# A two-layer transformer trunk with a linear and a sparse-attention mixer

A Trainium2 kernel in Tile, and a series of changes to it. Each change is traced through the code, then its result is given.

The kernel runs four feed-forward blocks around an even mixer and an odd mixer, on activations kept transposed in eight SBUF tiles `h[m]`. Weights stream in as the list `chunks`: a DMA fills a `wraw` tile, `w_split` makes a high part on A and a low part on V or G in two `whi` and two `wlo` slots, and `w_get` hands the parts out in list order to three-matmul products in `mm3`. The odd mixer rotates queries and keys, scores keys with a small index product, picks 128 keys per row with 24 paired rounds of `V.max` and `V.match_replace`, and turns the picks into a mask in `make_bias`. It then runs `scores`, `turn` and `values` per query block j and head group g, and `oo` projects the result back into `h`. All matmul results pass through eight PSUM banks of tag `ps`, and Tile derives the waits between engines from the accesses to each tile.

## The inputs

The reference program's inputs, by name, type and shape:

~~~text
x: float32 [1, 512, 1024]
positions: int32 [1, 512]
ffn1_norm: float32 [2, 1024]
ffn1_wi: float32 [2, 1024, 5632]
ffn1_wo: float32 [2, 2816, 1024]
mix_norm: float32 [2, 1024]
ffn2_norm: float32 [2, 1024]
ffn2_wi: float32 [2, 1024, 5632]
ffn2_wo: float32 [2, 2816, 1024]
even_w_in: float32 [1, 1024, 2064]
gla_gate_w: float32 [1, 16, 256]
gla_gate_b: float32 [1, 256]
gla_out_norm: float32 [1, 512]
pool_w: float32 [1, 4, 128, 128]
pool_scale: float32 [1, 512]
even_w_out: float32 [1, 1024, 1024]
odd_w_in: float32 [1, 1024, 1860]
odd_w_out: float32 [1, 1024, 1024]
final_norm: float32 [1024]
~~~

## The kernel

This version passes the check below. Parts that the changes do not touch are left out, as marked.

~~~python
import math
from contextlib import ExitStack
import numpy as np
import concourse.bass as bass
import concourse.tile as tile
from concourse import mybir
from concourse._compat import with_exitstack
F32 = mybir.dt.float32
F32R = mybir.dt.float32r
I32 = mybir.dt.int32
U8 = mybir.dt.uint8
AF = mybir.ActivationFunctionType
ALU = mybir.AluOpType
P = 128
S = 512
D = 1024
KD = D // P
DFF = 2816
NF = DFF // P
HF = NF // 2
WRAW = 2
EPS = 1e-6
NEG_FILL = -3.0e38
NEG_TAKEN = -3.4e38
NEG_BIAS = -1.0e30
LEVELS = (64, 32, 16, 8, 4, 2)
WINDOWS = (2, 4, 8, 16)
MAGIC = 12582912.0
def _parts(value, bits):
    out, r = [], value
    for b in bits:
        q = 2.0 ** (math.floor(math.log2(abs(r))) - b + 1)
        p = math.floor(r / q) * q if b < 24 else r
        out.append(float(np.float32(p)))
        r -= out[-1]
    return out
TWO_PI = 2.0 * math.pi
BIG = TWO_PI * 4096.0
BIG_PARTS = _parts(BIG, (7, 7, 8, 24))
PI_PARTS = _parts(TWO_PI, (10, 10, 24))
C_GAIN = {"f1_0": 0, "mix_0": 8, "f2_0": 16, "f1_1": 24, "mix_1": 32, "f2_1": 40, "fin": 48}
C_GB = 56
C_ON = 58
C_PS = 62
C_INVA = 66
C_INVI = 67
C_SGNA = 68
C_SGNI = 69
C_CNT = 70
NCST = 86
@with_exitstack
def trunk(ctx, tc, xT, pos, wi, wo, wev, walr, gw, pw, wevo, wod, wodx, wodo, cst, cident, cperm, cscan, clev, ccaus,
          out):
    nc = tc.nc
    V, A, G, T = nc.vector, nc.scalar, nc.gpsimd, nc.tensor
    ctx.enter_context(tc.manual_schedule())
    const = ctx.enter_context(tc.tile_pool(name="const", bufs=1))
    wpool = ctx.enter_context(tc.tile_pool(name="wpool", bufs=2))
    hgpool = ctx.enter_context(tc.tile_pool(name="hgpool", bufs=1))
    small = ctx.enter_context(tc.tile_pool(name="small", bufs=2))
    psum = ctx.enter_context(tc.tile_pool(name="psum", bufs=8, space=bass.MemoryType.PSUM))
    nps = [0]
    def bank(name="ps"):
        nps[0] += 1
        return psum.tile([P, S], F32, tag="ps", name=f"{name}{nps[0]}")
    chunks = []
    def ffn_chunks(i):
        for half in range(2):
            chunks.extend((wi[i, half * HF + f], V) for f in range(HF))
            chunks.extend((wo[i, half, c, :, 0:min(16, KD * HF - 16 * c) * P], V) for c in range(6))
    ffn_chunks(0)
    EVEN0 = len(chunks)
    chunks.append((walr, V))
    chunks.extend((wev[c], G if c else V) for c in range(8))
    chunks.extend((wevo[c], V if c > 1 else G) for c in range(4))
    ffn_chunks(1)
    ffn_chunks(2)
    chunks.append((wod[0], V))
    chunks.append((wodx, V))
    chunks.extend((wod[c], G) for c in (1, 6, 2, 3, 4, 5))
    chunks.extend((wodo[c], V if c > 1 else G) for c in range(4))
    ffn_chunks(3)
    halved = {1, EVEN0 + 1}
    raws, parts = {}, {}
    at = {"load": 0, "split": 0, "use": 0}
    def w_tile():
        c = at["load"]
        raws[c] = wpool.tile([P, 2048], F32, tag="wraw", name=f"wr{c}", bufs=WRAW)
        at["load"] += 1
        return raws[c]
    def w_load():
        if at["load"] < len(chunks):
            src = chunks[at["load"]][0]
            nc.sync.dma_start(w_tile()[:, 0:src.shape[-1]], src)
    def w_split(pieces=None, before=None):
        c = at["split"]
        if c >= len(chunks):
            return
        at["split"] += 1
        src, eng = chunks[c]
        hi = wpool.tile([P, 2048], F32R, tag="whi", name=f"wh{c}")
        lo = wpool.tile([P, 2048], F32R, tag="wlo", name=f"wl{c}")
        raw = raws.pop(c)
        parts[c] = (hi, lo)
        if pieces is None:
            n = src.shape[-1] // (2 if c in halved else 1)
            pieces = [(p, p + n) for p in range(0, src.shape[-1], n)]
        for n, (p0, p1) in enumerate(pieces):
            if before is not None:
                before(n)
            A.activation(hi[:, p0:p1], raw[:, p0:p1], AF.Copy)
            eng.tensor_tensor(lo[:, p0:p1], raw[:, p0:p1], hi[:, p0:p1], op=ALU.subtract)
        w_load()
    def w_get():
        at["use"] += 1
        return parts.pop(at["use"] - 1)
    def mm3(ps, st, mv, start, stop):
        T.matmul(ps, st[0], mv[0], start=start, stop=False)
        T.matmul(ps, st[0], mv[1], start=False, stop=False)
        T.matmul(ps, st[1], mv[0], start=False, stop=stop)
    def col(pair, a, b):
        return pair[0][:, a:b], pair[1][:, a:b]
    h = []
    for m in range(KD):
        h.append(const.tile([P, S], F32, name=f"h{m}"))
    hg = [None] * KD
    acc = const.tile([P, S], F32, name="acc")
    R = const.tile([P, S], F32, name="R")
    rcol = const.tile([P, 4], F32, name="rcol")
    cs = const.tile([P, NCST], F32, name="cs")
    ident = const.tile([P, P], F32, name="ident")
    ones = const.tile([P, 2], F32, name="ones")
    dummy = const.tile([P, 1], F32, name="dummy")
# ... lines 134 to 136 left out
    eps = const.tile([P, 1], F32, name="eps")
    G.memset(eps, EPS)
    def table(func):
        A.activation(dummy, dummy, func)
    def rsqrt_cols(dst, ms, n, name):
        m_ = small.tile([P, n], F32, tag="rs_m", name=f"{name}_m")
        V.tensor_scalar(m_, ms, EPS, None, op0=ALU.add)
        s_ = small.tile([P, n], F32, tag="rs_s", name=f"{name}_s")
        A.activation(s_, ms, AF.Sqrt, bias=eps)
        r_ = small.tile([P, n], F32, tag="rs_r", name=f"{name}_r")
        V.reciprocal(r_, s_)
        t_ = small.tile([P, n], F32, tag="rs_t", name=f"{name}_t")
        V.tensor_tensor(t_, r_, r_, op=ALU.mult)
        V.tensor_tensor(t_, t_, m_, op=ALU.mult)
        V.tensor_scalar(t_, t_, -0.5, 1.5, op0=ALU.mult, op1=ALU.add)
        V.tensor_tensor(dst, r_, t_, op=ALU.mult)
    def spread(ps, cols, js=range(4)):
        for j in js:
            T.matmul(ps[:, j * P:(j + 1) * P], cols[:, j:j + 1].to_broadcast([P, P]), ident,
                     start=True, stop=True)
    def post(m, gain):
        gc = cs[:, C_GAIN[gain] + m:C_GAIN[gain] + m + 1]
        hi = hgpool.tile([P, S], F32R, tag=f"hgh{m}", name=f"hgh{m}_{gain}")
        lo = hgpool.tile([P, S], F32R, tag=f"hgl{m}", name=f"hgl{m}_{gain}")
        A.activation(hi, h[m], AF.Copy, scale=gc)
        V.scalar_tensor_tensor(lo, h[m], gc, hi, op0=ALU.mult, op1=ALU.subtract)
        hg[m] = (hi, lo)
    def squares(m, eng=None, a=0, b=S):
        if m == 0:
            A.activation(acc[:, a:b], h[m][:, a:b], AF.Square)
        else:
            sq = small.tile([P, S], F32, tag="sq", name=f"sq{m}")
            A.activation(sq[:, a:b], h[m][:, a:b], AF.Square)
            (eng or G).tensor_tensor(acc[:, a:b], acc[:, a:b], sq[:, a:b], op=ALU.add)
    def norm_a(js=range(4), more=None):
        if more is not None:
            a, b = js[0] * P, js[-1] * P + P
            V.tensor_tensor(acc[:, a:b], acc[:, a:b], more[:, a:b], op=ALU.add)
        st = bank("st")
        for j in js:
            T.matmul(st[:, j:j + 1], acc[:, j * P:(j + 1) * P], ones[:, 0:1], start=True, stop=True)
        a, b = js[0], js[-1] + 1
        rsqrt_cols(rcol[:, a:b], st[:, a:b], b - a, "n")
    def norm_b():
        rb = bank("rb")
        spread(rb, rcol)
        A.activation(R, rb, AF.Copy)
    bg = []
    def bg_step():
        if bg:
            bg.pop(0)()
    def ffn(i, next_gain):
        with tc.tile_pool(name=f"ffn{i}", bufs=1) as fp, tc.tile_pool(name=f"ffnt{i}", bufs=3) as ft:
            def evac(f, gp, up):
                g1 = ft.tile([P, S], F32, tag="g1", name=f"g1_{f}")
                V.tensor_tensor(g1, gp, R, op=ALU.mult)
                A.activation(g1, g1, AF.Silu)
                u1 = ft.tile([P, S], F32, tag="u1", name=f"u1_{f}")
                V.tensor_tensor(u1, up, R, op=ALU.mult)
                V.tensor_tensor(u1, g1, u1, op=ALU.mult)
                hi = fp.tile([P, S], F32R, tag=f"acth{f % HF}", name=f"acth{f}")
                lo = fp.tile([P, S], F32R, tag=f"actl{f % HF}", name=f"actl{f}")
                A.activation(hi, u1, AF.Copy)
                V.tensor_tensor(lo, u1, hi, op=ALU.subtract)
                return hi, lo
            last_ffn = next_gain is None
            if last_ffn:
                y = ft.tile([P, KD, S], F32, tag="y", name="y", bufs=1)
            for half in range(2):
                act, waiting = [], []
                for f in range(half * HF, (half + 1) * HF):
                    w = w_get()
                    gp, up = bank("g"), bank("u")
                    order = [(k, s) for s in range(2) for k in range(KD)]
                    if f == 0:
                        order = [(k, s) for k in range(KD) for s in range(2)]
                    for n, (k, s) in enumerate(order):
                        if f == 1 and n == KD:
                            if i == 0:
                                norm_a()
                                table(AF.Silu)
                            else:
                                norm_b()
                        mm3((gp, up)[s], col(w, k * 256 + s * P, k * 256 + (s + 1) * P), hg[k], k == 0, k == KD - 1)
                    waiting.append((f, gp, up))
                    if f == 0:
                        if i > 0:
                            norm_a()
                            table(AF.Silu)
                    else:
                        if f == 1 and i == 0:
                            norm_b()
                        for x in waiting:
                            act.append(evac(*x))
                        waiting = []
                    w_split()
                    bg_step()
                    bg_step()
# ... lines 235 to 237 left out
                def out_block(ps, m, f, a, b):
                    n = m * HF + f
                    w = wcur[n // 16]
                    mm3(ps[:, a:b], col(w, (n % 16) * P, (n % 16 + 1) * P), (act[f][0][:, a:b], act[f][1][:, a:b]),
                        f == 0, f == HF - 1)
                wcur = {}
                last = half == 1 and next_gain is None
                for m in range(KD - 2 if last else KD):
                    ps = bank("o")
                    for f in range(HF):
                        n = m * HF + f
                        if n % 16 == 0:
                            wcur[n // 16] = w_get()
                        out_block(ps, m, f, 0, S)
                        if n % 16 == 15:
                            w_split()
                            bg_step()
                    V.scalar_tensor_tensor(h[m], ps, 0.5, h[m], op0=ALU.mult, op1=ALU.add)
                    if half == 1:
                        if next_gain is not None:
                            post(m, next_gain)
                        else:
                            A.activation(y[:, m, :], h[m], AF.Copy, scale=cs[:, C_GAIN["fin"] + m:C_GAIN["fin"] + m + 1])
                        squares(m, V if m == KD - 1 else G)
                    if m == KD - 1:
                        w_split()
                        bg_step()
                if last:
                    for c in (4, 5):
                        if c not in wcur:
                            wcur[c] = w_get()
                    pso = [bank("o"), bank("o")]
                    sq7 = small.tile([P, S], F32, tag="sq", name="sq7")
                    def piece(m, a, b, middle=None):
                        ps = pso[m - KD + 2]
                        for f in range(HF):
                            if f == 5 and middle is not None:
                                middle()
                            out_block(ps, m, f, a, b)
# ... lines 277 to 283 left out
                    def final(a, b, pool_m):
                        rb = bank("rb")
                        spread(rb, rcol, range(a // P, b // P))
                        A.activation(R[:, a:b], rb[:, a:b], AF.Copy)
                        for m in range(KD):
                            if m in pool_m:
                                G.tensor_tensor(y[:, m, a:b], y[:, m, a:b], R[:, a:b], op=ALU.mult)
                            else:
                                V.tensor_tensor(y[:, m, a:b], y[:, m, a:b], rb[:, a:b], op=ALU.mult)
                            if m % 4 == 3:
                                nc.sync.dma_start(out[:, m - 3:m + 1, a:b], y[:, m - 3:m + 1, a:b])
# ... lines 295 to 300 left out
    def proj(w, half, fill=()):
        ps = bank("pj")
        fill = list(fill)
        per = -(-len(fill) // KD)
        for k in range(KD):
            mm3(ps, col(w, k * 256 + half * P, k * 256 + (half + 1) * P), hg[k], k == 0, k == KD - 1)
            for x in fill[k * per:(k + 1) * per]:
                x()
        return ps
    def two_banks(name):
        return bank(name + "a"), bank(name + "b")
    def even_mixer():
        with tc.tile_pool(name="ev", bufs=1) as ev, tc.tile_pool(name="evt", bufs=2) as et:
            scan_m = ev.tile([P, S], F32, tag="scan_m", name="scan_m")
            nc.sync.dma_start(scan_m, cscan)
            lev_m = ev.tile([P, len(LEVELS) * 64], U8, name="lev_m")
            lev_f = et.tile([P, len(LEVELS) * 64], F32, tag="dk", name="lev_f")
            nc.sync.dma_start(lev_f, clev)
            gw_sb = ev.tile([16, 256], F32, name="gw_sb")
            nc.sync.dma_start(gw_sb, gw)
            pw_sb = ev.tile([P, 4 * P], F32, name="pw_sb")
            nc.sync.dma_start(pw_sb, pw)
            kb = []
            for i in range(3):
                t = ev.tile([P, 2 * S], F32, tag=f"kb{i}", name=f"kb{i}")
# ... lines 326 to 328 left out
            for i in range(2):
                t = ev.tile([P, 2 * S], F32, name=f"qb{i}")
# ... lines 331 to 333 left out
            heads2 = ev.tile([P, 2], F32, name="heads2")
# ... lines 335 to 337 left out
            alr = ev.tile([16, S], F32, tag="alr", name="alr")
            k_sb = ev.tile([P, 2 * S], F32, name="k_sb")
            q_sb = ev.tile([P, 2 * S], F32, name="q_sb")
            v_sb = ev.tile([P, 4 * S], F32, name="v_sb")
            b = ev.tile([P, 2 * S], F32, name="b")
            az = ev.tile([P, 2 * S], F32, tag="ke", name="az")
            mn = ev.tile([P, 2 * S], F32, tag="qe", name="mn")
            def half_(x, t):
                return x[:, t * S:(t + 1) * S]
# ... lines 347 to 382 left out
            SD = ev.tile([P, 16 * P], F32, name="SD")
            lev, dkq = {}, {}
            def lev_a(li):
                B = LEVELS[li]
# ... lines 387 to 389 left out
                dk = et.tile([P, 2 * S], F32, tag="dk", name=f"dk{li}")
# ... lines 391 to 397 left out
            def lev_b(li):
                B = LEVELS[li]
                hf = B // 2
                lo = lev[li]
                V.tensor_tensor(kb[li % 3].rearrange("p (n c) -> p n c", c=B)[:, :, 0:hf],
                                k_sb.rearrange("p (n c) -> p n c", c=B)[:, :, 0:hf], lo, op=ALU.mult)
                qv = qbuf[li % 2].rearrange("p (a h n c) -> p a h n c", a=8, h=2, c=hf)
                for hh in range(2):
                    r = slice(64 * hh, 64 * hh + 64)
                    V.tensor_tensor(qv[r, :, hh], q_sb[r].rearrange("p (a n c) -> p a n c", a=8, c=B)[:, :, :, hf:B],
                                    dkq[li][r].rearrange("p (a n c) -> p a n c", a=8, c=hf), op=ALU.mult)
            def lev_mm(li):
                pl = two_banks("lv")
                kt_, qt_ = kb[li % 3], qbuf[li % 2]
                lev[li] = pl
                def one(n):
                    T.matmul(pl[n // 4][:, (n % 4) * P:(n % 4 + 1) * P], kt_[:, n * P:(n + 1) * P], qt_[:, n * P:(n + 1) * P],
                             start=True, stop=True)
                return [lambda n=n: one(n) for n in range(8)]
            def lev_merge(li):
                B = LEVELS[li]
                hf = B // 2
                pl = lev[li]
                mk = lev_m[:, li * 64:(li + 1) * 64].rearrange("p (n c) -> p n c", c=hf)[:, None, :, :].to_broadcast(
                    [P, 8, P // B, hf])
                for t in range(2):
                    V.copy_predicated(
                        SD[:, t * 1024:(t + 1) * 1024].rearrange("p (a n c) -> p a n c", a=8, c=B)[:, :, :, hf:B],
                        mk, pl[t].rearrange("p (a n c) -> p a n c", a=8, c=hf))
            qk = ev.tile([P, 2 * S], F32, tag="ke", name="qk")
            pd = bank("dg")
            def diag():
                def one(n):
                    T.matmul(pd[:, 2 * n:2 * n + 2], qk[:, n * P:(n + 1) * P], heads2, start=True, stop=True)
                return [lambda n=n: one(n) for n in range(8)]
            def diag_merge():
                V.tensor_tensor(SD.rearrange("p (a c) -> p a c", c=P), ident[:, None, :].to_broadcast([P, 16, P]),
                                pd[:, 0:16, None].to_broadcast([P, 16, P]), op=ALU.mult)
# ... lines 436 to 438 left out
            def v_mm(w, kh, j, fill=()):
                per = -(-len(fill) // 4)
                for k in range(4):
                    mm3(pv[j], col(hg[kh * 4 + k], j * P, (j + 1) * P), col(w, k * S, (k + 1) * S),
                        kh == 0 and k == 0, kh == 1 and k == 3)
                    for x in fill[k * per:(k + 1) * per]:
                        x()
# ... lines 446 to 454 left out
            def v_out(j):
                A.activation(half_(v_sb, j), pv[j], AF.Copy, scale=rcol[:, j:j + 1])
# ... lines 457 to 477 left out
            def pool_mm(gi, wt, fill):
                return proj(wt, gi % 2, fill)
            def pool_a(gi, pu):
                up_ = et.tile([P, 16 + S], F32, tag="upad", name=f"upad{gi}")
                G.memset(up_[:, 0:16], 0.0)
                V.tensor_tensor(up_[:, 16:], pu, R, op=ALU.mult)
                return up_
            def pool_b(gi, up_):
                w = WINDOWS[gi]
                cur, sh = up_, 1
                while sh < w:
                    nx = et.tile([P, 16 + S], F32, tag=f"pool{sh in (1, 4)}", name=f"pl{gi}_{sh}", bufs=1)
# ... lines 490 to 492 left out
                pp = ev.tile([P, S], F32, tag=f"pp{gi}", name=f"pp{gi}")
# ... lines 494 to 506 left out
            aa = ev.tile([P, 32], F32, name="aa")
# ... lines 508 to 513 left out
            ae = ev.tile([P, 32], F32, name="ae")
# ... lines 515 to 517 left out
            ke = ev.tile([P, 2 * S], F32, tag="ke", name="ke")
            qe = ev.tile([P, 2 * S], F32, tag="qe", name="qe")
# ... lines 520 to 537 left out
            def near(hh, t, j):
                r = slice(64 * hh, 64 * hh + 64)
                T.matmul(p1[hh][0:64, t * 256 + j * 64:t * 256 + j * 64 + 64],
                         ke[r, t * S + 2 * j * 64:t * S + 2 * j * 64 + 64],
                         qe[r, t * S + (2 * j + 1) * 64:t * S + (2 * j + 2) * 64], start=True, stop=True)
            nears = [lambda hh=hh, t=t, j=j: near(hh, t, j) for hh in range(2) for t in range(2) for j in range(4)]
            sdv = SD.rearrange("p (a c) -> p a c", c=P)
            def near_out():
                for hh in range(2):
                    A.activation(sdv[0:64, hh:16:2, 64:128],
                                 p1[hh][0:64, :].rearrange("p (a c) -> p a c", c=64), AF.Copy)
# ... lines 549 to 551 left out
            for t in range(2):
                fk = ev.tile([P, 2 * S], F32, tag=f"kb{t}", name=f"far{t}")
# ... lines 554 to 569 left out
                def two(hh, j):
                    r = slice(64 * hh, 64 * hh + 64)
                    T.matmul(p2[hh][:, j * P:(j + 1) * P], far[("k2a", "k2b")[j], t][r], far[("q2a", "q2b")[j], t][r],
                             start=True, stop=True)
                def five(hh, j):
                    r = slice(64 * hh, 64 * hh + 64)
                    T.matmul(p5[hh][:, j * 256:(j + 1) * 256], far["k5", t][r, j * P:(j + 1) * P],
                             far["q5", t][r], start=True, stop=True)
                return [lambda x=x, hh=hh, j=j: x(hh, j) for x in (two, five) for hh in range(2) for j in range(2)]
            for hd in range(4):
# ... lines 580 to 584 left out
                sg = ev.tile([P, S], F32, name=f"sgate{hd}")
# ... lines 586 to 588 left out
                if hd % 2 == 1:
                    w_split()
            table(AF.Sqrt)
            SA, SB = [], []
            for a_ in range(4):
                SA.append(hgpool.tile([P, S], F32, tag=f"hgl{a_}", name=f"SA{a_}"))
                SB.append(hgpool.tile([P, 256], F32, tag=f"hgh{a_ + 4}", name=f"SB{a_}"))
            def far_out(t):
                p2, p5 = pf[t]
                for hh in range(2):
                    a_ = hh * 2 + t
                    A.activation(SA[a_][:, 0:128], p2[hh][:, 0:128], AF.Copy)
                    V.tensor_copy(SA[a_][:, 384:512], p2[hh][:, 128:256])
                    A.activation(SA[a_][:, 128:384], p5[hh][:, 0:256], AF.Copy)
                    V.tensor_copy(SB[a_], p5[hh][:, 256:512])
            far_out(0)
            for gi in range(4):
                pq = bank("pw")
                T.matmul(pq, pw_sb[:, gi * P:(gi + 1) * P], pps[gi], start=True, stop=True)
                sc = cs[:, C_PS + gi:C_PS + gi + 1]
                hi = ev.tile([P, S], F32R, tag=("alr", "scan_m", "mixph2", "mixph3")[gi], name=f"mixph{gi}")
                lo = ev.tile([P, S], F32R, tag=f"pp{gi}", name=f"mixpl{gi}")
                A.activation(hi, pq, AF.Copy, scale=sc)
                V.scalar_tensor_tensor(lo, pq, sc, hi, op0=ALU.mult, op1=ALU.subtract)
                pm.append((hi, lo))
            for x in far_mm(1):
# ... lines 615 to 618 left out
            def head(hd):
                hi = (hd % 2) * 2 + hd // 2
                po = bank("oh")
                def sd(j):
                    a_ = (hd // 2 * 4 + j) * 2 + hd % 2
                    return SD[:, a_ * P:(a_ + 1) * P]
                def vs(j):
                    return v_sb[:, j * S + hd * P:j * S + (hd + 1) * P]
                T.matmul(po[:, 128:512], vs(0), SA[hi][:, 0:384], start=True, stop=False)
                T.matmul(po[:, 0:128], vs(0), sd(0), start=False, stop=False)
                T.matmul(po[:, 256:512], vs(1), SB[hi], start=False, stop=False)
# ... lines 630 to 632 left out
                sq = small.tile([P, S], F32, tag="sq", name=f"osq{hd}")
                A.activation(sq, po, AF.Square)
                sqs.append(sq)
                V.scalar_tensor_tensor(sgs[hd], po, cs[:, C_ON + hd:C_ON + hd + 1], sgs[hd], op0=ALU.mult, op1=ALU.mult)
            def head_stat(hd):
                for j in range(4):
                    T.matmul(stat[:, hd * 4 + j:hd * 4 + j + 1], sqs[hd][:, j * P:(j + 1) * P], ones[:, 1:2],
                             start=True, stop=True)
            head(0)
            head(1)
# ... lines 643 to 648 left out
            def eo_pool(m):
                if m % 2 == 0:
                    wts[m // 2] = w_get()
                peo[m] = bank("eo")
                for n in range(4, 8):
                    c0 = (m % 2) * 1024 + n * P
                    mm3(peo[m], col(wts[m // 2], c0, c0 + P), pm[n - 4], n == 4, False)
            eo_pool(0)
            head_stat(3)
            orr = ev.tile([P, 16], F32, name="orr")
# ... lines 659 to 662 left out
            for hd in range(4):
# ... lines 664 to 666 left out
                hl = ev.tile([P, 2 * S], F32R, tag=("kb0", "kb1", "kb2", "ke")[hd], name=f"mixo{hd}")
# ... lines 668 to 671 left out
            for m in range(KD):
                if m > 3:
                    eo_pool(m)
                for n in range(4):
                    c0 = (m % 2) * 1024 + n * P
                    mm3(peo[m], col(wts[m // 2], c0, c0 + P), om[n], False, n == 3)
                V.tensor_tensor(h[m], peo[m], h[m], op=ALU.add)
                post(m, "f2_0")
                if m % 2 == 1:
                    w_split()
                squares(m, V if m == KD - 1 else G)
    tabs = {}
    def rope_tables(rp, rt):
        pi_ = rt.tile([P, S], I32, name="pos_i")
        nc.sync.dma_start(pi_, bass.AP(tensor=pos.tensor, offset=pos.offset, ap=[[0, P], [1, S]]))
        pf = rt.tile([P, S], F32, name="pos_f")
        bg.append(lambda: V.tensor_copy(pf, pi_))
        halfpi = rt.tile([P, 1], F32, name="halfpi")
        V.memset(halfpi, math.pi / 2)
        def one(nm, ci, cg):
            co = rp.tile([P, S], F32, tag=f"cos{nm}", name=f"cos{nm}")
            si = rp.tile([P, S], F32, tag=f"sin{nm}", name=f"sin{nm}")
            tabs[nm] = (co, si)
            r = rt.tile([P, S], F32, name=f"ang{nm}")
            n = rt.tile([P, S], F32, name=f"turn{nm}")
            s_ = rt.tile([P, S], F32, name=f"hs{nm}")
            bg.append(lambda: V.tensor_scalar(r, pf, cs[:, ci:ci + 1], None, op0=ALU.mult))
            def turns(unit):
                V.tensor_scalar(n, r, 1.0 / unit, MAGIC, op0=ALU.mult, op1=ALU.add)
                V.tensor_scalar(n, n, -MAGIC, None, op0=ALU.add)
            def less(c):
                V.scalar_tensor_tensor(r, n, -c, r, op0=ALU.mult, op1=ALU.add)
            for unit, pts in ((BIG, BIG_PARTS), (TWO_PI, PI_PARTS)):
                bg.append(lambda unit=unit: turns(unit))
                for c in pts:
                    bg.append(lambda c=c: less(c))
            def sines():
                A.activation(s_, r, AF.Sin, scale=0.5)
                A.activation(r, r, AF.Abs)
                A.activation(n, r, AF.Sin, scale=-0.5, bias=halfpi)
            bg.append(sines)
            def outs():
                V.scalar_tensor_tensor(si, n, cs[:, cg:cg + 1], s_, op0=ALU.mult, op1=ALU.mult)
                A.activation(s_, s_, AF.Square)
                V.tensor_scalar(co, s_, -2.0, 1.0, op0=ALU.mult, op1=ALU.add)
            bg.append(outs)
        one("i", C_INVI, C_SGNI)
        one("a", C_INVA, C_SGNA)
    def odd_mixer():
        with tc.tile_pool(name="od", bufs=1) as od, tc.tile_pool(name="odt", bufs=2) as ot:
            caus = od.tile([P, P], F32, name="caus")
            nc.sync.dma_start(caus, ccaus)
            qki = od.tile([P, 4 * S], F32, tag="x8", name="qki")
# ... lines 725 to 728 left out
            def tmp(tag, bufs, name):
                return ot.tile([P, S], F32, tag=tag, name=name, bufs=bufs)
            def part(ps, w, half, ks, width=256):
                for k in ks:
                    c0 = k * width + half * P
                    mm3(ps, col(w, c0, c0 + P), hg[k], k == 0, k == KD - 1)
            lo_k, hi_k = range(4), range(4, 8)
            wqi = w_get()
            pqi = [proj(wqi, 0)]
            norm_a()
            qx = [tmp("pr", 8, "qx0")]
            A.activation(qx[0], pqi[0], AF.Copy)
            pqi.append(proj(wqi, 1))
            qx.append(tmp("pr", 8, "qx1"))
            A.activation(qx[1], pqi[1], AF.Copy)
            w_split()
            pqs = [bank("qs")]
            T.matmul(pqs[0], perm[:, 0:P], qx[0], start=True, stop=True)
            norm_b()
            cosi, sini = tabs["i"]
# ... lines 749 to 751 left out
            G.tensor_tensor(sina, sina, R, op=ALU.mult)
            def rope_i(dst, x, xs):
                m2 = tmp("pth", 4, "m2")
                V.tensor_tensor(dst, x, cosi, op=ALU.mult)
                V.tensor_tensor(m2, xs, sini, op=ALU.mult)
                V.tensor_tensor(dst, dst, m2, op=ALU.add)
            wx = w_get()
            pki = bank("ki")
            part(pki, wx, 0, lo_k, P)
            pqs.append(bank("qs"))
            T.matmul(pqs[1], perm[:, 0:P], qx[1], start=True, stop=True)
            part(pki, wx, 0, hi_k, P)
            rope_i(qi[0], qx[0], pqs[0])
            rope_i(qi[1], qx[1], pqs[1])
            V.tensor_tensor(cosa, cosa, R, op=ALU.mult)
            kx = tmp("pr", 8, "kx")
            A.activation(kx[0:68], pki[0:68], AF.Copy)
            table(AF.Exp)
            w_split()
            sums = []
            def rope_sums(eng=G):
                for dst, xs in sums:
                    eng.tensor_tensor(dst, dst, xs, op=ALU.add)
                sums.clear()
            def rope_a(dst, ps):
                xs = tmp("pth", 4, "xs")
                A.activation(xs[0:64], ps[64:128], AF.Copy)
                A.activation(xs[64:128], ps[0:64], AF.Copy)
                V.tensor_tensor(dst, ps, cosa, op=ALU.mult)
                G.tensor_tensor(xs, xs, sina, op=ALU.mult)
                sums.append((dst, xs))
            kr, qr = [], []
            wt = w_get()
            pk0 = bank("pj")
            part(pk0, wt, 0, lo_k)
            pkd, pks = bank("kd"), bank("ks")
            T.matmul(pkd, perm[0:64, P:2 * P], kx[0:64], start=True, stop=True)
            T.matmul(pks, perm[0:64, 2 * P:3 * P], kx[0:64], start=True, stop=True)
            pwi = bank("wi")
            for j in range(4):
# ... lines 792 to 794 left out
            wiS = od.tile([P, 16], F32, name="wiS")
# ... lines 796 to 798 left out
            kr.append(rp.tile([P, S], F32, tag="cosi", name="kr0"))
            kr.append(rp.tile([P, S], F32, tag="sini", name="kr1"))
            rope_a(kr[0], pk0)
            isc = {}
            def index(j):
                n = (j + 1) * P
                sc = od.tile([P, n], F32, name=f"isc{j}")
                for hd in range(4):
                    r = slice(64 * (hd % 2), 64 * (hd % 2) + 64)
                    pl = bank("lg")
                    T.matmul(pl[:, 0:n], qi[hd // 2][r, j * P:(j + 1) * P], ki[r, 0:n], start=True, stop=True)
                    rl = tmp("pr", 8, f"rl{j}_{hd}")
                    A.activation(rl[:, 0:n], pl[:, 0:n], AF.Relu)
                    wc = wiS[:, j * 4 + hd:j * 4 + hd + 1]
                    if hd == 0:
                        V.tensor_scalar(sc, rl[:, 0:n], wc, 0.0, op0=ALU.mult, op1=ALU.add)
                    else:
                        V.scalar_tensor_tensor(sc, rl[:, 0:n], wc, sc, op0=ALU.mult, op1=ALU.add)
                G.affine_select(sc[:, j * P:n], sc[:, j * P:n], pattern=[[-1, P]], compare_op=ALU.is_ge,
                                fill=NEG_FILL, base=0, channel_multiplier=1)
                isc[j] = sc
            def choose(js):
                m8s = {}
                for j in js:
                    m8s[j] = ot.tile([P, 8], F32, tag=f"m8{j}", name=f"m8_{j}_{len(rounds)}")
                    V.max(m8s[j], isc[j])
                for j in js:
                    V.match_replace(out=isc[j], in_to_replace=m8s[j], in_values=isc[j], imm_value=NEG_TAKEN)
            for j in (1, 2, 3):
                index(j)
            rounds = [(1, 3)] * 8 + [(1, 2)] * 8 + [(2, 3)] * 8
            def choose_some(n):
                for _ in range(min(n, len(rounds))):
                    choose(rounds.pop(0))
            bias = {0: caus}
            ovh, ovl = [], []
            for g in range(2):
                t = od.tile([P, 4 * S], F32R, tag=("x8", "oTh1")[g], name=f"oTh{g}")
                ovh.append(t.rearrange("p (a c) -> p a c", c=S))
                t = od.tile([P, 4 * S], F32R, name=f"oTl{g}")
                ovl.append(t.rearrange("p (a c) -> p a c", c=S))
            probs = {}
            def scores(j, g):
                n = (j + 1) * P
                prs = []
                for r in range(4):
                    hd = g * 4 + r
                    ps = bank("sc")
                    T.matmul(ps[:, 0:n], qr[hd][:, j * P:(j + 1) * P], kr[g][:, 0:n], start=True, stop=True)
                    per = (4, 2, 1, 1)[j]
                    if r % per == 0:
                        both = tmp("pr", 8, f"pr{j}_{hd}")
                    pr = both[:, (r % per) * n:(r % per + 1) * n]
                    mx = ot.tile([P, 1], F32, tag="mx", name=f"mx{j}_{hd}", bufs=4)
                    V.tensor_tensor_reduce(out=pr[:, 0:n], in0=ps[:, 0:n], in1=bias[j], op0=ALU.add, op1=ALU.min,
                                           scale=-(P ** -0.5), scalar=3.0e38, accum_out=mx)
                    sm = ot.tile([P, 1], F32, tag="sm", name=f"sm{j}_{hd}", bufs=8)
                    A.activation(pr[:, 0:n], pr[:, 0:n], AF.Exp, scale=-1.0, bias=mx, accum_out=sm)
                    prs.append((pr, sm))
                for pr, sm in prs:
                    V.reciprocal(sm, sm)
                    if j < 2:
                        A.activation(pr[:, 0:n], pr[:, 0:n], AF.Copy, scale=sm)
                    else:
                        G.tensor_scalar(pr[:, 0:n], pr[:, 0:n], sm, 0.0, op0=ALU.mult, op1=ALU.add)
                probs[j, g] = [x[0] for x in prs]
            ptbs = {}
            def turn(j, g):
                prs = probs.pop((j, g))
                ptbs[j, g] = []
                for s_ in range(j + 1):
                    pt = bank("pt")
                    for r in range(4):
                        T.transpose(pt[:, r * P:(r + 1) * P], prs[r][:, s_ * P:(s_ + 1) * P], ident)
                    ph = ot.tile([P, S], F32R, tag="pth", name=f"pth{j}_{g}_{s_}", bufs=4)
                    pl = ot.tile([P, S], F32R, tag="ptl", name=f"ptl{j}_{g}_{s_}", bufs=4)
                    A.activation(ph, pt, AF.Copy)
                    V.tensor_tensor(pl, pt, ph, op=ALU.subtract)
                    ptbs[j, g].append((ph, pl))
            def values(j, g):
                pts = ptbs.pop((j, g))
                po = bank("po")
                for s_ in range(j + 1):
                    mm3(po, col(v_sb, s_ * 256 + g * P, s_ * 256 + (g + 1) * P), pts[s_], s_ == 0, s_ == j)
                oh = ovh[g][:, :, j * P:(j + 1) * P]
                pov = po.rearrange("p (a c) -> p a c", c=P)
                A.activation(oh, pov, AF.Copy)
                V.tensor_tensor(ovl[g][:, :, j * P:(j + 1) * P], pov, oh, op=ALU.subtract)
            v_sb = (od.tile([P, 4 * 256], F32R, name="v_hi"), od.tile([P, 4 * 256], F32R, name="v_lo"))
            def v_tile(j):
                ps = bank("v")
                for k in range(KD):
                    mm3(ps[:, 0:256], col(hg[k], j * P, (j + 1) * P), col(wv, k * 256, (k + 1) * 256),
                        k == 0, k == KD - 1)
                hi, lo = col(v_sb, j * 256, (j + 1) * 256)
                A.activation(hi, ps[:, 0:256], AF.Copy, scale=rcol[:, j:j + 1])
                V.scalar_tensor_tensor(lo, ps[:, 0:256], rcol[:, j:j + 1], hi, op0=ALU.mult, op1=ALU.subtract)
            wts, pso = {}, {}
            def oo(m, a, b_):
                if m % 2 == 0 and m // 2 not in wts:
                    wts[m // 2] = w_get()
                if (m, a) not in pso:
                    pso[m, a] = bank("oo")
                for k in range(KD):
                    mm3(pso[m, a][:, a:b_], col(wts[m // 2], (m % 2) * 1024 + k * P, (m % 2) * 1024 + (k + 1) * P),
                        (ovh[k // 4][:, k % 4, a:b_], ovl[k // 4][:, k % 4, a:b_]), k == 0, k == KD - 1)
                V.tensor_tensor(h[m][:, a:b_], pso[m, a][:, a:b_], h[m][:, a:b_], op=ALU.add)
            pk1 = proj(wt, 1)
            choose_some(3)
            rope_a(kr[1], pk1)
            rope_sums()
            w_split()
            wv = w_get()
            for j in range(4):
                v_tile(j)
                choose_some(2 if j == 3 else 1)
            w_split()
            def make_bias(j):
                G.tensor_scalar(isc[j], isc[j], NEG_TAKEN, NEG_BIAS, op0=ALU.is_gt, op1=ALU.mult)
                bias[j] = isc[j]
            after = {3: [(make_bias, 1)], 5: [(scores, 0, 0)], 6: [(turn, 0, 0), (scores, 1, 0), (make_bias, 2), (make_bias, 3)],
                     7: [(values, 0, 0), (turn, 1, 0)]}
            for t in range(8):
                if t % 2 == 0:
                    wt = w_get()
                ps = proj(wt, t % 2)
                qr.append(od.tile([P, S], F32, name=f"qr{t}"))
                rope_a(qr[t], ps)
                choose_some(3 if t < 2 else 2)
                if t % 2 == 1:
                    rope_sums(V if t in (3, 7) else G)
                    w_split()
                for fn, *args in after.get(t, ()):
                    fn(*args)
            for fn, *args in ((scores, 2, 0), (values, 1, 0), (scores, 0, 1), (scores, 1, 1), (turn, 2, 0), (turn, 0, 1), (values, 2, 0), (turn, 1, 1), (values, 0, 1),
                              (values, 1, 1), (scores, 3, 0), (oo, 0, 0, 256), (scores, 2, 1),
                              (turn, 3, 0), (oo, 1, 0, 256), (values, 3, 0), (scores, 3, 1),
                              (turn, 2, 1), (oo, 2, 0, 256), (values, 2, 1), (turn, 3, 1),
                              (oo, 3, 0, 256), (values, 3, 1)):
                fn(*args)
            for m in range(KD):
                if m < 4:
                    oo(m, 256, 512)
                else:
                    oo(m, 0, 512)
                post(m, "f2_1")
                if m % 2 == 1:
                    w_split()
                squares(m, V if m == KD - 1 else G)
    V.memset(R, 0.0)
    nc.sync.dma_start(h[0], xT[:, 0, :])
    nc.sync.dma_start(cs, cst)
    raw0 = w_tile()
    first = [(0, 256), (256, 512), (512, 1024), (1024, 1536), (1536, 2048)]
    for n, (p0, p1) in enumerate(first):
        nc.sync.dma_start(raw0[:, p0:p1], chunks[0][0][:, p0:p1])
        for m in ((1,), (2,), (3, 4), (5, 6), (7,))[n]:
            nc.sync.dma_start(h[m], xT[:, m, :])
# ... lines 957 to 959 left out
    for n in range(3):
        T.matmul(warm, R[:, 0:P], R, start=n == 0, stop=n == 2)
    w_split(first, lambda n: [post(m, "f1_0") for m in ((0,), (1,), (2, 3), (4, 5), (6, 7))[n]])
    table(AF.Sqrt)
    w_split()
    for m in range(KD):
        squares(m, V)
    ffn(0, "mix_0")
    even_mixer()
    rp = ctx.enter_context(tc.tile_pool(name="rope", bufs=1))
    with tc.tile_pool(name="ropet", bufs=1) as rt:
        rope_tables(rp, rt)
        ffn(1, "f1_1")
    assert not bg
    ffn(2, "mix_1")
    odd_mixer()
    ffn(3, None)
def _cols(v):
    return np.asarray(v).reshape(-1, P).T
def _ktile(w):
    k = w.shape[0] // P
    return np.ascontiguousarray(w.reshape(k, P, -1).transpose(1, 0, 2).reshape(P, -1))
def _constants():
# ... lines 983 to 994 left out
    lev = np.zeros((P, len(LEVELS), 64), f)
    for li, B in enumerate(LEVELS):
        hf = B // 2
        m = (p[:, None] // B == np.arange(P // B)[None]) & (p[:, None] % B < hf)
# ... lines 999 to 1004 left out
def _layout(i):
# ... lines 1006 to 1029 left out
    def outw(w):
        t = w.reshape(KD, P, 4, 2, P).transpose(2, 1, 3, 0, 4)
        return np.ascontiguousarray(t.reshape(4, P, 2048))
    a["wevo"] = outw(i["even_w_out"][0])
    w = i["odd_w_in"][0]
    a["wod"] = np.stack([_ktile(w[:, 1536:1792]), _ktile(w[:, 1024:1280])]
                        + [_ktile(w[:, 256 * t:256 * t + 256]) for t in range(4)] + [_ktile(w[:, 1280:1536])])
    a["wodx"] = _ktile(np.pad(w[:, 1792:1860], ((0, 0), (0, P - 68))))
# ... lines 1038 to 1049 left out
_ORDER = ["xT", "pos", "wi", "wo", "wev", "walr", "gw", "pw", "wevo", "wod", "wodx", "wodo",
          "cst", "cident", "cperm", "cscan", "clev", "ccaus"]
def kernel(**inputs):
# ... lines 1053 to 1055 left out
    lay = _layout(inputs)
    arrays, args = {}, []
    for name in _ORDER:
        a = np.ascontiguousarray(lay[name])
        arrays[f"in_{name}_dram"] = a
        args.append(nc.dram_tensor(f"in_{name}_dram", a.shape, mybir.dt.from_np(a.dtype), kind="ExternalInput").ap())
    o = nc.dram_tensor("out_0_dram", (P, KD, S), F32, kind="ExternalOutput").ap()
    with tile.TileContext(nc) as tc:
        trunk(tc, *args, o)
    r = _run(nc, [arrays], core_ids=[0])
    y = r.results[0]["out_0_dram"]
    return np.ascontiguousarray(y.transpose(2, 1, 0).reshape(1, S, D))
~~~

## The check

Each version is built for the chip and then run in the instruction-level simulator with its race detector on. The run must end, and the outputs must be finite and agree with the reference within bounds. A version can fail by a data race (a PSUM bank conflict among them), a semaphore race, a deadlock, NaN or inf, wrong values, a read of memory that it has not written, or a refusal by the build. The simulator fills memory that was never written with NaN and refuses most reads of bytes that still belong to an earlier tile. Tile gives a tile its slot at its first write; tiles of one tag take their slots in the order in which the code first writes them, while other ready work may be reordered; a deadlock over slots is found when the kernel is built.

## Change 1, to the kernel above

~~~diff
--- before.py
+++ after.py
@@ -77,7 +77,7 @@
     ffn_chunks(2)
     chunks.append((wod[0], V))
     chunks.append((wodx, V))
-    chunks.extend((wod[c], G) for c in (1, 6, 2, 3, 4, 5))
+    chunks.extend((wod[c], V if c == 6 else G) for c in range(1, 7))
     chunks.extend((wodo[c], V if c > 1 else G) for c in range(4))
     ffn_chunks(3)
     halved = {1, EVEN0 + 1}
@@ -774,7 +774,7 @@
                     eng.tensor_tensor(dst, dst, xs, op=ALU.add)
                 sums.clear()
             def rope_a(dst, ps):
-                xs = tmp("pth", 4, "xs")
+                xs = small.tile([P, S], F32, tag="sq", name="xs")
                 A.activation(xs[0:64], ps[64:128], AF.Copy)
                 A.activation(xs[64:128], ps[0:64], AF.Copy)
                 V.tensor_tensor(dst, ps, cosa, op=ALU.mult)
@@ -908,33 +908,29 @@
             rope_a(kr[1], pk1)
             rope_sums()
             w_split()
-            wv = w_get()
-            for j in range(4):
-                v_tile(j)
-                choose_some(2 if j == 3 else 1)
-            w_split()
             def make_bias(j):
                 G.tensor_scalar(isc[j], isc[j], NEG_TAKEN, NEG_BIAS, op0=ALU.is_gt, op1=ALU.mult)
                 bias[j] = isc[j]
-            after = {3: [(make_bias, 1)], 5: [(scores, 0, 0)], 6: [(turn, 0, 0), (scores, 1, 0), (make_bias, 2), (make_bias, 3)],
-                     7: [(values, 0, 0), (turn, 1, 0)]}
+            after = {4: [(scores, 0, 0)], 5: [(turn, 0, 0), (make_bias, 1)], 6: [(scores, 1, 0)], 7: [(turn, 1, 0)]}
             for t in range(8):
                 if t % 2 == 0:
                     wt = w_get()
                 ps = proj(wt, t % 2)
                 qr.append(od.tile([P, S], F32, name=f"qr{t}"))
                 rope_a(qr[t], ps)
-                choose_some(3 if t < 2 else 2)
+                for fn, *args in after.get(t, ()):
+                    fn(*args)
+                choose_some((3, 3, 3, 2, 2, 2, 2, 2)[t])
                 if t % 2 == 1:
                     rope_sums(V if t in (3, 7) else G)
                     w_split()
-                for fn, *args in after.get(t, ()):
-                    fn(*args)
-            for fn, *args in ((scores, 2, 0), (values, 1, 0), (scores, 0, 1), (scores, 1, 1), (turn, 2, 0), (turn, 0, 1), (values, 2, 0), (turn, 1, 1), (values, 0, 1),
-                              (values, 1, 1), (scores, 3, 0), (oo, 0, 0, 256), (scores, 2, 1),
-                              (turn, 3, 0), (oo, 1, 0, 256), (values, 3, 0), (scores, 3, 1),
-                              (turn, 2, 1), (oo, 2, 0, 256), (values, 2, 1), (turn, 3, 1),
-                              (oo, 3, 0, 256), (values, 3, 1)):
+            wv = w_get()
+            for fn, *args in ((v_tile, 0), (choose_some, 2), (make_bias, 2), (make_bias, 3), (v_tile, 1), (scores, 0, 1), (scores, 1, 1),
+                              (v_tile, 2), (values, 0, 0), (turn, 0, 1), (scores, 2, 0), (v_tile, 3), (values, 1, 0), (turn, 1, 1),
+                              (values, 0, 1), (scores, 2, 1), (turn, 2, 0), (values, 1, 1),
+                              (scores, 3, 0), (values, 2, 0), (oo, 0, 0, 256), (turn, 2, 1), (scores, 3, 1),
+                              (oo, 1, 0, 256), (w_split,), (values, 2, 1), (turn, 3, 0), (oo, 2, 0, 256), (values, 3, 0),
+                              (oo, 3, 0, 256), (turn, 3, 1), (values, 3, 1)):
                 fn(*args)
             for m in range(KD):
                 if m < 4:
~~~

The change loads wod[6] after the query chunks, runs v_tile after the query loop, moves xs to the sq tag of small, and reorders choose_some, make_bias, scores, turn and values. Two things are to be checked: whether every round that touches isc[j] precedes make_bias(j), and whether each w_get returns the chunk its user expects, with slots of whi and wlo free for every w_split.

`rounds` holds eight `(1, 3)`, eight `(1, 2)` and eight `(2, 3)`, popped from the front, so `isc[1]` is touched by rounds 1 to 16 and the other two up to round 24. Three run after `pk1`, and t = 0 to 4 add 3, 3, 3, 2, 2, which makes 16. `(make_bias, 1)` stands in the list for t = 5, ahead of that trip's `choose_some`. Trips 5 to 7 add six, and `(choose_some, 2)` makes 24 before `(make_bias, 2)`. Each mask is built from a finished selection.

The list now runs `wod[1]`, `wod[2]` to `wod[5]`, `wod[6]`, `wodo`. The gets run keys, four query pairs, `wv`, then `wts`, so they agree. After the loop `wod[6]` and `wodo[0]` fill the two slots. `(w_split,)` stands after `(v_tile, 3)`, so `wodo[1]` takes the slot of `wod[6]`, and `(oo, 2, 0, 256)` gets it afterwards.

`xs` needs two `sq` slots, since `rope_sums` follows every second `rope_a`, and `small` has two. In `pth` and `ptl` the third tile of `(turn, 2, 0)` finds four slots taken and waits for `(values, 1, 1)`, whose matmuls need only tiles already written, so no circle forms.

Verdict: it passes the check.

Result: the version passed the check.

## Change 2, to the kernel above

~~~diff
--- before.py
+++ after.py
@@ -840,12 +840,15 @@
             probs = {}
             def scores(j, g):
                 n = (j + 1) * P
-                prs = []
+                per = (4, 2, 1, 1)[j]
+                pss, prs = [], []
                 for r in range(4):
+                    if r % per == 0:
+                        psb = bank("sc")
+                    pss.append(psb[:, (r % per) * n:(r % per + 1) * n])
+                    T.matmul(pss[r], qr[g * 4 + r][:, j * P:(j + 1) * P], kr[g][:, 0:n], start=True, stop=True)
+                for r, ps in enumerate(pss):
                     hd = g * 4 + r
-                    ps = bank("sc")
-                    T.matmul(ps[:, 0:n], qr[hd][:, j * P:(j + 1) * P], kr[g][:, 0:n], start=True, stop=True)
-                    per = (4, 2, 1, 1)[j]
                     if r % per == 0:
                         both = tmp("pr", 8, f"pr{j}_{hd}")
                     pr = both[:, (r % per) * n:(r % per + 1) * n]
~~~

The change makes scores issue all four matmuls first, packing several heads into one psb bank where they fit, and reduces from slices of it afterwards. Two things are to be checked: whether each head's columns in psb keep their products through the later start=True matmuls into that bank, and whether each slice in pss matches the n columns that tensor_tensor_reduce reads for that head.

For j = 0, 1, 2, 3 the width n is 128, 256, 384, 512 and `per` is 4, 2, 1, 1, so the slices of one `psb` are disjoint and end at column 512, 512, 384, 512 of 512. Each head's product is one matmul with `start=True, stop=True`. The Trainium skill's page "PSUM — Partial Sum Buffer" says that such a matmul clears written-bits over the bank and leaves the data of columns it does not write. No second matmul accumulates into a head's columns, so the cleared bits decide nothing and the earlier products stay.

`pss[r]` is already n columns wide, so `ps[:, 0:n]` is the whole slice. `enumerate(pss)` pairs slice r with `hd = g * 4 + r`, the index used in `qr[g * 4 + r]`, and `bias[j]` is also n wide. All matmuls into a bank stand before its reductions, and Tile orders V's reads behind them. A call holds at most four of the eight banks and reads them all itself, so it never waits on later code.

Verdict: it passes the check.

Result: the version passed the check.

## Change 3, on top of change 2

~~~diff
--- before.py
+++ after.py
@@ -77,7 +77,7 @@
     ffn_chunks(2)
     chunks.append((wod[0], V))
     chunks.append((wodx, V))
-    chunks.extend((wod[c], G) for c in (1, 6, 2, 3, 4, 5))
+    chunks.extend((wod[c], V if c == 6 else G) for c in range(1, 7))
     chunks.extend((wodo[c], V if c > 1 else G) for c in range(4))
     ffn_chunks(3)
     halved = {1, EVEN0 + 1}
@@ -774,7 +774,7 @@
                     eng.tensor_tensor(dst, dst, xs, op=ALU.add)
                 sums.clear()
             def rope_a(dst, ps):
-                xs = tmp("pth", 4, "xs")
+                xs = small.tile([P, S], F32, tag="sq", name="xs")
                 A.activation(xs[0:64], ps[64:128], AF.Copy)
                 A.activation(xs[64:128], ps[0:64], AF.Copy)
                 V.tensor_tensor(dst, ps, cosa, op=ALU.mult)
@@ -853,14 +853,14 @@
                         both = tmp("pr", 8, f"pr{j}_{hd}")
                     pr = both[:, (r % per) * n:(r % per + 1) * n]
                     mx = ot.tile([P, 1], F32, tag="mx", name=f"mx{j}_{hd}", bufs=4)
-                    V.tensor_tensor_reduce(out=pr[:, 0:n], in0=ps[:, 0:n], in1=bias[j], op0=ALU.add, op1=ALU.min,
+                    V.tensor_tensor_reduce(out=pr[:, 0:n], in0=ps, in1=bias[j], op0=ALU.add, op1=ALU.min,
                                            scale=-(P ** -0.5), scalar=3.0e38, accum_out=mx)
                     sm = ot.tile([P, 1], F32, tag="sm", name=f"sm{j}_{hd}", bufs=8)
                     A.activation(pr[:, 0:n], pr[:, 0:n], AF.Exp, scale=-1.0, bias=mx, accum_out=sm)
                     prs.append((pr, sm))
                 for pr, sm in prs:
                     V.reciprocal(sm, sm)
-                    if j < 2:
+                    if j == 0:
                         A.activation(pr[:, 0:n], pr[:, 0:n], AF.Copy, scale=sm)
                     else:
                         G.tensor_scalar(pr[:, 0:n], pr[:, 0:n], sm, 0.0, op0=ALU.mult, op1=ALU.add)
@@ -907,38 +907,37 @@
                         (ovh[k // 4][:, k % 4, a:b_], ovl[k // 4][:, k % 4, a:b_]), k == 0, k == KD - 1)
                 V.tensor_tensor(h[m][:, a:b_], pso[m, a][:, a:b_], h[m][:, a:b_], op=ALU.add)
             pk1 = proj(wt, 1)
-            choose_some(3)
+            choose_some(4)
             rope_a(kr[1], pk1)
             rope_sums()
-            w_split()
-            wv = w_get()
-            for j in range(4):
-                v_tile(j)
-                choose_some(2 if j == 3 else 1)
             w_split()
             def make_bias(j):
                 G.tensor_scalar(isc[j], isc[j], NEG_TAKEN, NEG_BIAS, op0=ALU.is_gt, op1=ALU.mult)
                 bias[j] = isc[j]
-            after = {3: [(make_bias, 1)], 5: [(scores, 0, 0)], 6: [(turn, 0, 0), (scores, 1, 0), (make_bias, 2), (make_bias, 3)],
-                     7: [(values, 0, 0), (turn, 1, 0)]}
+            after = {5: [(scores, 0, 0), (make_bias, 1)], 6: [(turn, 0, 0), (scores, 1, 0)]}
             for t in range(8):
                 if t % 2 == 0:
                     wt = w_get()
                 ps = proj(wt, t % 2)
                 qr.append(od.tile([P, S], F32, name=f"qr{t}"))
                 rope_a(qr[t], ps)
-                choose_some(3 if t < 2 else 2)
+                for fn, *args in after.get(t, ()):
+                    fn(*args)
+                choose_some(1)
                 if t % 2 == 1:
                     rope_sums(V if t in (3, 7) else G)
                     w_split()
-                for fn, *args in after.get(t, ()):
-                    fn(*args)
-            for fn, *args in ((scores, 2, 0), (values, 1, 0), (scores, 0, 1), (scores, 1, 1), (turn, 2, 0), (turn, 0, 1), (values, 2, 0), (turn, 1, 1), (values, 0, 1),
-                              (values, 1, 1), (scores, 3, 0), (oo, 0, 0, 256), (scores, 2, 1),
-                              (turn, 3, 0), (oo, 1, 0, 256), (values, 3, 0), (scores, 3, 1),
-                              (turn, 2, 1), (oo, 2, 0, 256), (values, 2, 1), (turn, 3, 1),
-                              (oo, 3, 0, 256), (values, 3, 1)):
+                choose_some((2, 2, 2, 1, 1, 1, 1, 0)[t])
+            wv = w_get()
+            for fn, *args in ((v_tile, 0), (turn, 1, 0), (v_tile, 1), (choose_some, 1),
+                              (v_tile, 2), (scores, 0, 1), (values, 0, 0), (choose_some, 1), (v_tile, 3), (scores, 1, 1), (choose_some, 1),
+                              (make_bias, 2), (make_bias, 3), (values, 1, 0), (turn, 0, 1), (scores, 2, 0),
+                              (turn, 1, 1), (scores, 2, 1), (values, 0, 1), (w_split,), (values, 1, 1),
+                              (turn, 2, 0), (scores, 3, 0), (values, 2, 0), (oo, 0, 0, 256), (turn, 2, 1), (scores, 3, 1),
+                              (oo, 1, 0, 256), (values, 2, 1), (turn, 3, 0), (oo, 2, 0, 256), (values, 3, 0),
+                              (turn, 3, 1), (oo, 3, 0, 256), (values, 3, 1)):
                 fn(*args)
+            assert not rounds
             for m in range(KD):
                 if m < 4:
                     oo(m, 256, 512)
~~~

The change moves v_tile and wod[6] behind the query loop, puts xs under the sq tag, redistributes choose_some, scales j == 1 probabilities on G, and reorders the tail. Two things are to be checked: whether every round on isc[j] runs before make_bias(j), with rounds empty at the assert, and whether the two sq slots cover every xs that is live until rope_sums.

Rounds 1 to 16 touch `isc[1]`; rounds up to 24 touch `isc[2]` and `isc[3]`. `choose_some(4)` runs first, and each trip adds one plus its entry of `(2, 2, 2, 1, 1, 1, 1, 0)`: 7, 10, 13, 15, 17 after t = 4. `(make_bias, 1)` runs at t = 5 before that trip's rounds, with 17 done; round 17 is a `(2, 3)`. Trips 5 to 7 reach 22. Of the three `(choose_some, 1)` entries two reach 24 and the third finds the list empty, because of `min(n, len(rounds))`. The masks for 2 and 3 follow, and `assert not rounds` holds.

`rope_a` takes one `sq` tile per call. The `xs` of `kr[0]` and `kr[1]` are summed right after the second; each query pair is summed at its odd t. So two are live and a third is first written after a sum that stands earlier in the code.

The `wod` chunks now end `wod[5]`, `wod[6]`, as the gets do, and the listed `w_split` follows `(v_tile, 3)`, which frees the slot of `wod[6]`. In the new tail at most four `pth` tiles wait for `values` and at most eight `pr` tiles wait for `turn`, which is what the slots hold.

Verdict: it passes the check.

Result: the version passed the check.

## Change 4, on top of change 3

~~~diff
--- before.py
+++ after.py
@@ -77,7 +77,7 @@
     ffn_chunks(2)
     chunks.append((wod[0], V))
     chunks.append((wodx, V))
-    chunks.extend((wod[c], V if c == 6 else G) for c in range(1, 7))
+    chunks.extend((wod[c], G) for c in (1, 6, 2, 3, 4, 5))
     chunks.extend((wodo[c], V if c > 1 else G) for c in range(4))
     ffn_chunks(3)
     halved = {1, EVEN0 + 1}
~~~

The change puts the wod chunks back in the order 1, 6, 2, 3, 4, 5 and computes the lo part of wod[6] on G. Two things are to be checked: whether lo of wod[6] is complete before any matmul reads it, and whether each w_get in the query loop and the one for wv returns the weights that its proj or v_tile needs.

`w_split` writes `hi` on A and then `lo` with `eng.tensor_tensor`, here on G, from SBUF tiles to an SBUF tile. `mm3` reads `lo` through `col`, and Tile makes the matmul wait for that write whichever engine issues it. The low part of `wod[6]` is complete when it is read.

`w_get` knows no names: it pops `parts` in list order. After the key weights `wod[1]`, the list holds 6, 2, 3, 4, 5, while the code takes four query pairs and then `wv`. So t = 0 and 1 project with `wod[6]`, the value columns 1280:1536. Trips 2 and 3 get `wod[2]`, trips 4 and 5 `wod[3]`, trips 6 and 7 `wod[4]`, and `wv` gets `wod[5]`, the query columns 768:1024.

Every one of these chunks is a `_ktile` of 256 columns, 2048 wide, so shapes and slots agree. `qr[0]` and `qr[1]` hold rotated values, the other queries sit two heads late, and `v_sb` holds query projections. The attention output is finite and wrong.

Verdict: it gives wrong values.

Result: the version gave wrong values.

~~~text
output 0 (1, 512, 1024): relative error 3.521e-01 (under 2e-2 is asked for); farthest at (0, 180, 36): -18.99056053161621 for 23.22151756286621
~~~

## Change 5, on top of change 1

~~~diff
--- before.py
+++ after.py
@@ -911,7 +911,7 @@
             def make_bias(j):
                 G.tensor_scalar(isc[j], isc[j], NEG_TAKEN, NEG_BIAS, op0=ALU.is_gt, op1=ALU.mult)
                 bias[j] = isc[j]
-            after = {4: [(scores, 0, 0)], 5: [(turn, 0, 0), (make_bias, 1)], 6: [(scores, 1, 0)], 7: [(turn, 1, 0)]}
+            after = {5: [(scores, 0, 0), (make_bias, 1)], 6: [(scores, 1, 0)], 7: [(turn, 0, 0)]}
             for t in range(8):
                 if t % 2 == 0:
                     wt = w_get()
@@ -920,13 +920,14 @@
                 rope_a(qr[t], ps)
                 for fn, *args in after.get(t, ()):
                     fn(*args)
-                choose_some((3, 3, 3, 2, 2, 2, 2, 2)[t])
+                choose_some(2)
                 if t % 2 == 1:
                     rope_sums(V if t in (3, 7) else G)
                     w_split()
             wv = w_get()
-            for fn, *args in ((v_tile, 0), (choose_some, 2), (make_bias, 2), (make_bias, 3), (v_tile, 1), (scores, 0, 1), (scores, 1, 1),
-                              (v_tile, 2), (values, 0, 0), (turn, 0, 1), (scores, 2, 0), (v_tile, 3), (values, 1, 0), (turn, 1, 1),
+            for fn, *args in ((v_tile, 0), (turn, 1, 0), (scores, 0, 1), (choose_some, 2), (v_tile, 1), (scores, 1, 1), (choose_some, 3),
+                              (make_bias, 2), (make_bias, 3), (v_tile, 2), (values, 0, 0), (turn, 0, 1), (v_tile, 3), (scores, 2, 0),
+                              (values, 1, 0), (turn, 1, 1),
                               (values, 0, 1), (scores, 2, 1), (turn, 2, 0), (values, 1, 1),
                               (scores, 3, 0), (values, 2, 0), (oo, 0, 0, 256), (turn, 2, 1), (scores, 3, 1),
                               (oo, 1, 0, 256), (w_split,), (values, 2, 1), (turn, 3, 0), (oo, 2, 0, 256), (values, 3, 0),
~~~

The change delays the first scores and turn calls, runs two choose_some rounds per query tile, and moves the remaining rounds between v_tile calls. Two things are to be checked: whether the pth, ptl and pr slots cover every tile waiting for turn or values in the new order, and whether every round that touches isc[1] has run before make_bias(1) at t == 5.

`pr` holds three tiles before `turn(0, 0)`, and its peak is eight, when `(scores, 2, 1)` joins the four of `(scores, 2, 0)`. The `pth` and `ptl` counts reach 3 after `(turn, 1, 0)`, `(turn, 0, 1)` and `(turn, 1, 1)`. `(values, 0, 1)` leaves two, so the third tile of `(turn, 2, 0)` waits for `(values, 1, 1)`, whose matmuls need only tiles already written. The slots suffice.

Three rounds run after `pk1`, and `choose_some(2)` adds ten for t = 0 to 4, which makes 13. `(make_bias, 1)` runs at t = 5 ahead of that trip's rounds, yet rounds 14, 15 and 16 are `(1, 2)` pairs. The mask is written in place: 104 picked entries per row become zero and all others `NEG_BIAS`.

Rounds 14 and 15 then each find eight of those zeros as the largest entries of `isc[1]` and overwrite them with `NEG_TAKEN`; round 16 does so after `scores(1, 0)`. `bias[1]` is that same tile. Picked keys are masked and the last 24 are never admitted, so the softmax of block 1 is wrong.

Verdict: it gives wrong values.

Result: the version gave wrong values.

~~~text
output 0 (1, 512, 1024): relative error 9.567e-02 (under 2e-2 is asked for); farthest at (0, 223, 15): -37.95873260498047 for -8.72055435180664
~~~
